# A change to a kernel

A Trainium2 kernel in raw Bass. Each change is traced through the code before it is run; then its result is given, and at the end why.

## The inputs

From the reference program:

~~~python
D_MODEL = 1024
BATCH = 1
SEQ = 256
DEPTH = 2
N_BRANCH = 4
MIX_W = 256
SGU_GROUPS = 4
SGU_CHUNK = 128
N_Q_HEADS = 4
N_KV_HEADS = 2
HEAD_DIM = 64
WINDOW = 128
ROT_DIM = HEAD_DIM // 4
ROPE_THETA = 500000.0
SHORT_CONV = 3
CONFORMER_CONV = 31
N_GROUPS = 4
EXPERTS_PER_GROUP = 4
N_EXPERTS = N_GROUPS * EXPERTS_PER_GROUP
TOP_K = 2
D_EXPERT = 256
EPS = 1e-6
IN_WIDTHS = (MIX_W, MIX_W,
             N_Q_HEADS * HEAD_DIM, N_KV_HEADS * HEAD_DIM, N_KV_HEADS * HEAD_DIM,
             MIX_W, MIX_W, MIX_W,
             MIX_W, MIX_W)
D_IN = sum(IN_WIDTHS)
kernel_name = 'hybrid_gated_branches_hier_moe'
_drawn_inputs = setup_inputs
def setup_inputs(seed: int = 0) -> dict:
    key = jax.random.key(seed)
    ks = jax.random.split(key, 32)
    L = DEPTH
    f32 = jnp.float32
    def nrm(k, shape, scale):
        return jax.random.normal(k, shape, dtype=f32) * scale
    def gain(k, shape):
        return 1.0 + nrm(k, shape, 0.02)
    return {
        'x': nrm(ks[0], (BATCH, SEQ, D_MODEL), 1.0),
        'positions': jnp.broadcast_to(jnp.arange(SEQ, dtype=jnp.int32)[None], (BATCH, SEQ)),
        'norm1_g': gain(ks[1], (L, D_MODEL)),
        'w_in': nrm(ks[2], (L, D_MODEL, D_IN), D_MODEL ** -0.5),
        'sgu_ln_g': gain(ks[3], (L, MIX_W)),
        'sgu_ln_b': nrm(ks[4], (L, MIX_W), 0.02),
        'sgu_w': nrm(ks[5], (L, SGU_GROUPS, SGU_CHUNK, SGU_CHUNK), SGU_CHUNK ** -0.5),
        'sgu_b': gain(ks[6], (L, SGU_GROUPS, SGU_CHUNK)),
        'q_norm_g': gain(ks[7], (L, HEAD_DIM)),
        'k_norm_g': gain(ks[8], (L, HEAD_DIM)),
        'sinks': nrm(ks[9], (L, N_Q_HEADS), 0.5),
        'conv3_w': nrm(ks[10], (L, SHORT_CONV, MIX_W), SHORT_CONV ** -0.5),
        'conv31_w': nrm(ks[11], (L, CONFORMER_CONV, MIX_W), CONFORMER_CONV ** -0.5),
        'conv31_b': nrm(ks[12], (L, MIX_W), 0.02),
        'cnorm_g': gain(ks[13], (L, MIX_W)),
        'cnorm_b': nrm(ks[14], (L, MIX_W), 0.02),
        'w_branch': nrm(ks[15], (L, N_BRANCH, MIX_W, D_MODEL), MIX_W ** -0.5),
        'w_gate': nrm(ks[16], (L, D_MODEL, N_BRANCH * D_MODEL), D_MODEL ** -0.5),
        'b_gate': nrm(ks[17], (L, N_BRANCH * D_MODEL), 0.02),
        'w_o': nrm(ks[18], (L, D_MODEL, D_MODEL), D_MODEL ** -0.5),
        'norm2_g': gain(ks[19], (L, D_MODEL)),
        'w_group': nrm(ks[20], (L, D_MODEL, N_GROUPS), D_MODEL ** -0.5),
        'b_group': nrm(ks[21], (L, N_GROUPS), 0.01),
        'w_expert': nrm(ks[22], (L, D_MODEL, N_EXPERTS), D_MODEL ** -0.5),
        'b_expert': nrm(ks[23], (L, N_EXPERTS), 0.01),
        'w_e_gate': nrm(ks[24], (L, N_EXPERTS, D_MODEL, D_EXPERT), D_MODEL ** -0.5),
        'w_e_up': nrm(ks[25], (L, N_EXPERTS, D_MODEL, D_EXPERT), D_MODEL ** -0.5),
        'w_e_down': nrm(ks[26], (L, N_EXPERTS, D_EXPERT, D_MODEL), D_EXPERT ** -0.5),
    }
def setup_inputs(seed=0):
    import zlib
    import numpy as np
    out = dict(_drawn_inputs(seed))
    spreads = {}
    factors = {'sgu_ln_g': 20.708,
     'sgu_ln_b': 13.836,
     'q_norm_g': 4.017,
     'k_norm_g': 6.623,
     'sinks': 69.518,
     'cnorm_g': 12.097,
     'cnorm_b': 12.986,
     'b_gate': 3.25,
     'b_group': 90.123,
     'b_expert': 20.924,
     'sgu_b': 5.951,
     'norm2_g': 3.518}
    for name, (base, spread) in spreads.items():
        noise = np.random.default_rng([zlib.crc32(name.encode()), seed]).standard_normal(out[name].shape)
        drawn = base * np.exp(spread * noise) if base else spread * noise
        out[name] = __import__('jax').numpy.asarray(drawn.astype(out[name].dtype))
    for name, factor in factors.items():
        out[name] = (out[name] * factor).astype(out[name].dtype)
    return out
~~~

## The kernel

This version passes the check below. Parts that the changes do not touch are left out, as marked.

~~~python
from contextlib import ExitStack
import numpy as np
import concourse.bass as bass
from concourse import mybir
F32 = mybir.dt.float32
F32R = mybir.dt.float32r
I32 = mybir.dt.int32
ALU = mybir.AluOpType
ACT = mybir.ActivationFunctionType
AX = mybir.AxisListType.X
P = 128
EPS = 1e-6
ROPE_THETA = 500000.0
NEG = -1.0e30
RAW = 4
PART = 4
UNIT = 2048
DMAS = 2
def trunk(nc, x_in, positions, norm1_g, w_in, sgu_ln_g, sgu_ln_b, sgu_w, sgu_b, q_norm_g, k_norm_g, sinks,
          conv3_w, conv31_w, conv31_b, cnorm_g, cnorm_b, w_branch, w_gate, b_gate, w_o,
          norm2_g, w_group, b_group, w_expert, b_expert, w_e_gate, w_e_up, w_e_down, out):
    DEPTH, D, D_IN = w_in.shape
    SEQ = x_in.shape[1]
    T = SEQ // P
    KT = D // P
    NBR, MIX = w_branch.shape[1], w_branch.shape[2]
    CT = MIX // P
    GS = sgu_w.shape[1]
    HD = q_norm_g.shape[1]
    NQ = sinks.shape[1]
    NKV = (D_IN - 7 * MIX - NQ * HD) // (2 * HD)
    NH = NQ + NKV
    ROT = HD // 4
    HALF = ROT // 2
    K3, K31 = conv3_w.shape[1], conv31_w.shape[1]
    NG = w_group.shape[2]
    NE = w_expert.shape[2]
    EPG = NE // NG
    F = w_e_gate.shape[3]
    FT = F // P
    NR = NG + NE
    assert (T, KT, CT, GS, NQ, NG, EPG, FT) == (2, 8, 2, 4, 4, 4, 4, 2) and SEQ == 256
    units_a = [("in", b, h) for b in range(4) for h in range(2)] + [("in_last", 4, h) for h in range(2)]
    GB = [0, 2, 4, 6, 1, 3, 5, 7]
# ... lines 45 to 50 left out
    NA, NM = len(units_a), len(units_m)
    assert all(n % r == 0 for n in (NA, NM) for r in (RAW, PART))
    G0, O0 = 10, 32
    GQ = [n for n, u in enumerate(units_a) if u[0] == "gate_q"]
    YU = [n for n, u in enumerate(units_a) if u[0] == "branch"]
    AHEAD = PART - 1
    def width(n, moe):
        kind = "gu" if moe else units_a[n][0]
        return UNIT // 2 if kind in ("in_last", "gate_q") else UNIT
    class At:
        def __init__(self, l, passes, moe):
            self.l, self.passes, self.moe = l, passes, moe
        def unit(self, n):
            return (self.l + 1) * NA + self.passes * NM + n if self.moe else self.l * NA + self.passes * NM + n
        def ring(self, n):
            return self.unit(n) + 1
        def slot(self, n, ring):
            return n % ring
        def landed(self, n):
            layers = self.l + 1 if self.moe else self.l
            return 16 * DMAS * (layers * (NA // RAW) + self.passes * (NM // RAW) + n // RAW + 1)
    with ExitStack() as ctx:
        def sb(name, shape, dt=F32):
            return ctx.enter_context(nc.sbuf_tensor(name, shape, dt))
        def sem(name):
            return ctx.enter_context(nc.semaphore(name))
# ... lines 77 to 105 left out
        NROW = K31 + 3 + K3
        rows = sb("rows", [NROW, MIX])
        BR = NBR * KT
# ... lines 109 to 113 left out
        ones = sb("ones", [P, P])
# ... lines 115 to 122 left out
        mhalf = sb("mhalf", [P, 16])
        warm = sb("warm", [1, 1])
        posi = sb("posi", [P, T], I32)
        cos_sin = sb("cos_sin", [P, 2, T, HALF])
        ssq = sb("ssq", [P, T])
        ssqh = sb("ssqh", [P, T, 2])
        ms1 = sb("ms1", [P, T])
        rs1 = sb("rs1", [P, T])
# ... lines 131 to 139 left out
        def take(n):
            at_small[0] += n
            return small[:, at_small[0] - n:at_small[0]]
        r1 = take(24 * T).rearrange("p (i t) -> p i t", t=T)
        r4 = take(12 * T * NG).rearrange("p (i t g) -> p i t g", t=T, g=NG)
# ... lines 145 to 152 left out
        tab = sb("tab", [P, 3, 8], I32)
        h_hi = a_hi[:, :].rearrange("p (k s) -> p k s", k=KT)
        h_lo = a_lo[:, :].rearrange("p (k s) -> p k s", k=KT)
        xt_hi = a_hi[:, :].rearrange("p (t k s) -> p t k s", t=T, k=KT)
# ... lines 157 to 186 left out
        Y_BANKS = ((4, 5), (6, 7), (4, 5), (6, 7), (1, 2), (3, 0), (4, 5), (6, 7))
        Y_AFTER = {2: 0, 3: 1, 6: 2, 7: 3}
        O_BANKS = ((1, 2), (3, 0))
        bank = [ctx.enter_context(nc.psum_tensor(f"bank{i}", [P, 512], F32)) for i in range(8)]
        landed = [sem(f"landed{i}") for i in range(RAW)]
        hi_done = sem("hi_done")
        split_done = sem("split_done")
        unit_used = sem("unit_used")
        x_loaded, pos_loaded = [sem(f"x_loaded{t}") for t in range(T)], sem("pos_loaded")
        par_g = sem("par_g")
        par_a, par_r = sem("par_a"), sem("par_r")
        pool_consts = sem("pool_consts")
        stored = sem("stored")
        dve_step = sem("dve_step")
        names = {}
        def S(name):
            if name not in names:
                names[name] = sem(name)
            return names[name]
        DVE_STEPS = 164
        class Steps:
            def __init__(self, eng, s):
                self.eng, self.s, self.n = eng, s, 0
                self.base = 0
            def at(self, base):
                self.base, self.n = base, 0
            def do(self, ins):
                ins.then_inc(self.s, 1)
                self.n += 1
                self.eng.wait_ge(self.s, self.base + self.n)
            def mark(self, ins):
                ins.then_inc(self.s, 1)
                self.n += 1
                return self.n
            def upto(self, n):
                self.eng.wait_ge(self.s, self.base + n)
        block = ctx.enter_context(nc.Block())
        @block.sync
        def _(sp):
            for t in range(T):
                sp.dma_start(x[:, t, :], x_in[0, P * t:P * t + P, :]).then_inc(x_loaded[t], 16)
            sp.dma_start(posi[:, :], positions[0].rearrange("(t p) -> p t", p=P),
                         allow_slow_non_contiguous=True).then_inc(pos_loaded, 16)
            def norm_gains(l):
                sp.dma_start(g1[:, :], norm1_g[l].rearrange("(p c) -> p c", c=KT)).then_inc(par_g, 16)
            def mixer_parameters(l):
                sp.dma_start(lng[:, :], row(sgu_ln_g, l)).then_inc(par_a, 16)
                sp.dma_start(lnb[:, :], row(sgu_ln_b, l)).then_inc(par_a, 16)
                sp.dma_start(sgw[:, :, :], sgu_w[l].rearrange("g t s -> t g s")).then_inc(par_a, 16)
                sp.dma_start(sgb[:, :], sgu_b[l]).then_inc(par_a, 16)
                sp.dma_start(qg[:, :], row(q_norm_g, l)).then_inc(par_a, 16)
                sp.dma_start(kg[:, :], row(k_norm_g, l)).then_inc(par_a, 16)
                sp.dma_start(snk[:, :], row(sinks, l)).then_inc(par_a, 16)
                r = 0
                for w, k in ((conv31_w, K31), (conv31_b, 1), (cnorm_g, 1), (cnorm_b, 1), (conv3_w, K3)):
                    src = w[l] if k > 1 else w[l].unsqueeze(0)
                    sp.dma_start(rows[r:r + k, :], src).then_inc(par_a, 16)
                    r += k
                sp.dma_start(brow[:, :], b_gate[l].rearrange("(r p) -> r p", p=P)).then_inc(par_a, 16)
            def row(w, l):
                return w[l].unsqueeze(0).to_broadcast([P, w.shape[1]])
            def router_parameters(l):
                sp.dma_start(wr[:, :, 0:NG], w_group[l].rearrange("(p c) e -> p c e", c=KT)).then_inc(par_r, 16)
                sp.dma_start(wr[:, :, NG:NR], w_expert[l].rearrange("(p c) e -> p c e", c=KT)).then_inc(par_r, 16)
                sp.dma_start(rb[0:NG, :], b_group[l].unsqueeze(1)).then_inc(par_r, 16)
                sp.dma_start(rb[NG:NR, :], b_expert[l].unsqueeze(1)).then_inc(par_r, 16)
                sp.dma_start(g2[:, :], norm2_g[l].rearrange("(p c) -> p c", c=KT)).then_inc(par_r, 16)
            def load(at, n, kind, i, h, l, e=None, table=False):
                slot = at.slot(n, RAW)
                sp.wait_ge(split_done, at.ring(n))
                if table:
                    sp.wait_ge(S("tab_ready"), l + 1)
                dst = raw[:, slot, :]
                for j in range(DMAS):
                    if kind == "in":
                        d = dst.rearrange("p (c m) -> p c m", c=4)[:, 2 * j:2 * j + 2, :]
                        s = w_in[l].rearrange("(p c) m -> p c m", c=KT)[:, 4 * h + 2 * j:4 * h + 2 * j + 2,
                                                                       512 * i:512 * i + 512]
                    elif kind == "in_last":
                        d = dst[:, 0:1024].rearrange("p (c m) -> p c m", c=4)[:, 2 * j:2 * j + 2, :]
                        s = w_in[l].rearrange("(p c) m -> p c m", c=KT)[:, 4 * h + 2 * j:4 * h + 2 * j + 2,
                                                                       512 * i:512 * i + 256]
                    elif kind == "gate":
                        d = dst.rearrange("p (c m) -> p c m", c=4)[:, 2 * j:2 * j + 2, :]
                        s = w_gate[l].rearrange("(p c) m -> p c m", c=KT)[:, 4 * h + 2 * j:4 * h + 2 * j + 2,
                                                                         512 * i:512 * i + 512]
                    elif kind == "gate_q":
                        d = dst[:, 512 * j:512 * j + 512]
                        s = w_gate[l].rearrange("(p c) m -> p c m", c=KT)[:, 2 * h + j, 512 * i:512 * i + 512]
                    elif kind == "branch":
                        d = dst.rearrange("p (r m) -> p r m", m=256)[:, 4 * j:4 * j + 4, :]
                        s = w_branch[l].rearrange("n (c p) m -> p (n c) m", p=P)[:, 4 * j:4 * j + 4, 256 * i:256 * i + 256]
                    elif kind == "out":
                        d = dst[:, 1024 * j:1024 * j + 1024]
                        s = w_o[l, P * (i + j):P * (i + j + 1), :]
                    elif kind == "gu":
                        d = dst[:, 1024 * j:1024 * j + 1024].rearrange("p (c f) -> p c f", c=4)
                        w = (w_e_gate, w_e_up)[j]
                        s = w[l, e].rearrange("(p c) f -> p c f", c=KT)[:, 4 * h:4 * h + 4, :]
                    else:
                        d = dst[:, 1024 * j:1024 * j + 1024]
                        s = w_e_down[l, e, P * j:P * j + P, :]
                    sp.dma_start(d, s).then_inc(landed[slot], 16)
            def first_units(at, l):
                for n in range(AHEAD):
                    load(at, n, *units_a[n], l)
            norm_gains(0)
            first_units(At(0, 0, False), 0)
            mixer_parameters(0)
            router_parameters(0)
            sp.wait_ge(S("tab_zero"), 1)
            for l in range(DEPTH):
                before = sp.value_load(tab[0:1, 0, 7:8], min_val=0, max_val=DEPTH * (NG + 1)) if l else 0
                at = At(l, before, False)
                for n in range(AHEAD, NA):
                    load(at, n, *units_a[n], l)
                with sp.Fori(0, NG - 1) as g:
                    at = At(l, before + g, True)
                    for n, (kind, i, h) in enumerate(units_m):
                        load(at, n, kind, i, h, l, g * EPG + i, table=n == NM - 1)
                npass = sp.value_load(tab[0:1, 0, 6:7], min_val=NG, max_val=NG + 1)
                with sp.Fori(NG - 1, npass) as p:
                    g = sp.value_load(tab[0:1, 0, bass.ds(p, 1)], min_val=0, max_val=NG - 1)
                    at = At(l, before + p, True)
                    for n, (kind, i, h) in enumerate(units_m):
                        load(at, n, kind, i, h, l, g * EPG + i)
                nxt = (l + 1) % DEPTH
                first_units(At(l + 1, before + npass, False), nxt)
                if l < DEPTH - 1:
                    sp.wait_ge(S("x_mid"), 4 * (l + 1))
# ... lines 317 to 328 left out
        def _(pool):
            k = [0]
            def step(ins):
                ins.then_inc(pool_consts, 1)
                k[0] += 1
                pool.wait_ge(pool_consts, k[0])
            g = nc.gpsimd
            step(g.memset(ones[:, :], 1.0))
            step(g.memset(ident[:, :], 0.0))
            step(g.affine_select(out=ident[:, :], in_=ident[:, :], compare_op=ALU.not_equal, fill=1.0, base=0,
                                 pattern=[[-1, P]], channel_multiplier=1))
            step(g.memset(mhalf[:, :], -0.5))
            def power(ready, dst, src, width, done, l):
                pool.wait_ge(S(ready), l + 1)
                g.tensor_tensor(dst, src, mhalf[:, 0:width], ALU.pow).then_inc(S(done), 1)
            def power1(l):
                for t in range(T):
                    pool.wait_ge(S("n1_ms"), T * l + t + 1)
                    g.tensor_tensor(rs1[:, t:t + 1], ms1[:, t:t + 1], mhalf[:, 0:1], ALU.pow).then_inc(S("n1_rs"), 1)
            power1(0)
            step(g.affine_select(out=below[:, :], in_=ones[:, :], compare_op=ALU.is_ge, fill=0.0, base=-1,
                                 pattern=[[1, P]], channel_multiplier=-1))
            step(g.affine_select(out=upto[:, :], in_=ones[:, :], compare_op=ALU.is_ge, fill=0.0, base=0,
                                 pattern=[[1, P]], channel_multiplier=-1))
            step(g.memset(amask[:, :], 0.0))
            step(g.affine_select(out=amask[:, 0:P], in_=amask[:, 0:P], compare_op=ALU.is_ge, fill=NEG, base=-1,
                                 pattern=[[1, P]], channel_multiplier=-1))
            step(g.affine_select(out=amask[:, P:2 * P], in_=amask[:, P:2 * P], compare_op=ALU.is_ge, fill=NEG, base=0,
                                 pattern=[[-1, P]], channel_multiplier=1))
            step(g.iota(iota[:, :], pattern=[[1, 512]], base=0, channel_multiplier=0,
                        allow_small_or_imprecise_dtypes=True))
            step(g.iota(icol[:, :], pattern=[[P, NG]], base=0, channel_multiplier=1,
                        allow_small_or_imprecise_dtypes=True))
            step(g.iota(widx[:, 0, :], pattern=[[-1, NG]], base=NG, channel_multiplier=0,
                        allow_small_or_imprecise_dtypes=True))
            step(g.iota(widx[:, 1, :], pattern=[[1, NG]], base=0, channel_multiplier=0,
                        allow_small_or_imprecise_dtypes=True))
            step(g.iota(widx[:, 2, :], pattern=[[1, NG]], base=1, channel_multiplier=0,
                        allow_small_or_imprecise_dtypes=True))
            step(g.memset(widx[:, 2, NG - 1:NG], 0.0))
            step(g.memset(sgsel[:, :], 1.0))
            w = MIX // GS
            step(g.affine_select(out=sgsel[:, :], in_=sgsel[:, :], compare_op=ALU.is_ge, fill=0.0, base=0,
                                 pattern=[[1, MIX]], channel_multiplier=-w))
            step(g.affine_select(out=sgsel[:, :], in_=sgsel[:, :], compare_op=ALU.is_ge, fill=0.0, base=w - 1,
                                 pattern=[[-1, MIX]], channel_multiplier=w))
            for l in range(DEPTH):
                power("v_ms", v_rs[:, :], v_ss[:, :], T, "v_rs_done", l)
                power("qk_ms", qkrs[:, :], qkss[:, :], T * NH, "qk_rs", l)
                power("n2_ms", rstd[:, :], ssq[:, :], T, "n2_rs", l)
                if l < DEPTH - 1:
                    power1(l + 1)
            pool.drain()
        @block.scalar
        def _(act):
            a = nc.scalar
            def hi(at, n):
                slot = at.slot(n, RAW)
                act.wait_ge(landed[slot], at.landed(n))
                act.wait_ge(unit_used, at.ring(n))
                w = width(n, at.moe)
                a.activation(w_hi[:, at.slot(n, PART), 0:w], raw[:, slot, 0:w], ACT.Copy).then_inc(hi_done, 1)
            def used(at, n):
                act.wait_ge(unit_used, at.unit(n) + PART + 1)
            def pass_tokens(half, slot):
                a.activation(g_hi[:, 4 * half:4 * half + 4, :], xg[:, 4 * half:4 * half + 4, bass.ds(slot, P)],
                             ACT.Copy).then_inc(S("gp_hi"), 1)
            def scale_rows(l, n, t):
                act.wait_ge(S(n + "_rs"), l + 1)
                a.activation(xn[:, t, :, :], x[:, t, :].rearrange("q (p c) -> q c p", c=KT), ACT.Identity,
                             scale=rstd[:, t:t + 1]).then_inc(S(n + "_xa"), 1)
            def square(t, h):
                a.activation(xnf[:, D * t + 512 * h:D * t + 512 * h + 512], x[:, t, 512 * h:512 * h + 512], ACT.Square,
                             accum_out=ssqh[:, t, h:h + 1]).then_inc(S("n1_ssq"), 1)
            act.wait_ge(S("ssq_zero"), 1)
            for t in range(T):
                act.wait_ge(x_loaded[t], 16)
                a.activation(xnf[:, D * t:D * t + D], x[:, t, :], ACT.Square,
                             accum_out=ssqh[:, t, 0:1]).then_inc(S("n1_ssq"), 2)
            hi(At(0, 0, False), 0)
            act.wait_ge(S("tab_zero"), 1)
            for l in range(DEPTH):
                act.wait_ge(par_g, 16 * (l + 1))
                for k in range(KT):
                    act.wait_ge(S("n1_t"), 4 * l + k % 4 + 1)
                    if k >= 4:
                        act.wait_ge(S("h_lo_done"), KT * l + k - 3)
                    a.activation(h_hi[:, k, :], bank[4 + k % 4][:, 256 * (k // 4):256 * (k // 4) + 256], ACT.Identity,
                                 scale=g1[:, k:k + 1]).then_inc(S("h_hi_done"), 1)
                before = act.value_load(tab[0:1, 0, 7:8], min_val=0, max_val=DEPTH * (NG + 1)) if l else 0
                at = At(l, before, False)
                if l == 0:
                    hi(at, 1)
                    hi(at, 2)
                    act.wait_ge(S("angles"), 1)
                    a.activation(cos_sin[:, :, :, :], rope[:, 0, 0:2, 0:2, :], ACT.Sin).then_inc(S("rope_ready"), 1)
                for n in range(AHEAD, 6):
                    hi(at, n)
                used(at, 1)
# ... lines 428 to 450 left out
                def gate(i):
                    h, n = i // NBR, i % NBR
                    used(at, GQ[3] if i == 7 else G0 + 2 * i + 1)
                    if i == 0:
                        act.wait_ge(S("cols_done"), l + 1)
                    for f in range(4):
                        if i == 6 and f == 0:
                            act.wait_ge(S("o_done"), l + 1)
                        k = 4 * h + f
                        a.activation(gates[:, h, n, f, :], bank[(2 * i + f // 2 + 1) % 4][:, 256 * (f % 2):256 * (f % 2) + 256],
                                     ACT.Sigmoid, bias=bgc[:, KT * n + k:KT * n + k + 1]).then_inc(S("gates_done"), 1)
# ... lines 462 to 482 left out
                gate(3)
                for i, b in enumerate((7, 4, 5)):
                    act.wait_ge(S("p_tp"), 3 * l + i + 1)
                    a.activation(p_t[:, 4 * i:4 * i + 4, :].rearrange("p a s -> p (a s)"), bank[b][:, :],
# ... lines 487 to 497 left out
                a.activation(d_sig[:, :, :].rearrange("p c s -> p (c s)"), d_acc[:, :, :].rearrange("p c s -> p (c s)"),
                             ACT.Square).then_inc(S("dsq_done"), 1)
                hi(at, 24)
                act.wait_ge(S("dv_done"), l + 1)
# ... lines 502 to 513 left out
                def merged_hi(k):
                    used(at, GQ[k // 2])
                    act.wait_ge(S("m_sum"), KT * l + k + 1)
                    a.activation(h_hi[:, k, :], prod[:, k % 2, 2, :], ACT.Copy).then_inc(S("m_hi_done"), 1)
                hi(at, 27)
                gate(6)
# ... lines 520 to 573 left out
                with act.Fori(0, npass) as p:
                    tile = act.value_load(tab[0:1, 1, bass.ds(p + 1, 1)], min_val=0, max_val=NG - 1)
                    PP = before + p
                    at = At(l, PP, True)
                    def silu(e):
                        act.wait_ge(unit_used, at.unit((1, 3, 6, 9)[e]) + PART + 1)
                        a.activation(sil[:, e % 2, :], bank[6 + e % 2][:, 0:F], ACT.Silu).then_inc(S("sil_done"), 1)
                    def hidden(e):
                        act.wait_ge(S("hid_tp"), EPG * PP + e + 1)
                        a.activation(hd_hi[:, e % 2, :, :].rearrange("p f s -> p (f s)"), bank[6 + e % 2][:, 0:F],
                                     ACT.Copy).then_inc(S("hd_hi_done"), 1)
                    a.activation(warm[:, 0:1], ones[0:1, 0:1], ACT.Silu)
                    hi(at, 3)
                    hi(at, 4)
# ... lines 588 to 602 left out
                    pass_tokens(1, tile * P)
                    ahead = At(l, PP + 1, True)
                    hi(ahead, 0)
                    hidden(3)
# ... lines 607 to 618 left out
        def _(dve):
            v = nc.vector
            step = Steps(dve, dve_step)
            def lo(at, n):
                slot, part = at.slot(n, RAW), at.slot(n, PART)
                dve.wait_ge(hi_done, at.unit(n) + 1)
                w = width(n, at.moe)
                v.tensor_tensor(w_lo[:, part, 0:w], raw[:, slot, 0:w], w_hi[:, part, 0:w].bitcast(F32),
                                ALU.subtract).then_inc(split_done, 1)
            def pass_low(passes, half, slot):
                dve.wait_ge(S("gp_hi"), 2 * passes + half + 1)
                k = slice(4 * half, 4 * half + 4)
                v.tensor_tensor(g_lo[:, k, :], xg[:, k, bass.ds(slot, P)], g_hi[:, k, :].bitcast(F32),
                                ALU.subtract).then_inc(S("gp_lo"), 1)
            def bc(ap, shape, axis):
                return ap.unsqueeze(axis).to_broadcast(shape)
            v.memset(ssqh[:, :, :], 0.0).then_inc(S("ssq_zero"), 1)
            v.memset(dpad[:, :, 0:K31 - 1], 0.0).then_inc(split_done, RAW)
            v.memset(bx[:, 0, 0:K3 - 1], 0.0).then_inc(unit_used, PART)
            v.memset(bx[:, 1, 0:K3 - 1], 0.0)
            v.memset(zero[:, :].bitcast(F32), 0.0).then_inc(S("zero_done"), 1)
            step.do(v.memset(tab_f[:, :, :], 0.0))
            v.tensor_copy(tab[:, :, :], tab_f[:, :, :]).then_inc(S("tab_zero"), 1)
            def rstd_input(l, n):
                dve.wait_ge(S(n + "_ssq"), T * (l + 1))
                v.tensor_scalar(ssq[:, :], ssq[:, :], 1.0 / D, EPS, ALU.mult, ALU.add).then_inc(S(n + "_ms"), 1)
            def scale_rows(l, n, t):
                dve.wait_ge(S(n + "_rs"), l + 1)
                v.tensor_scalar(xn[:, t, :, :], x[:, t, :].rearrange("q (p c) -> q c p", c=KT), rstd[:, t:t + 1], None,
                                ALU.mult).then_inc(S(n + "_xd"), 1)
            def rstd_rows(l):
                for t in range(T):
                    dve.wait_ge(S("n1_ssq"), 2 * T * l + 2 * t + 2)
                    v.tensor_scalar(ms1[:, t:t + 1], ssqh[:, t, 0:1], ssqh[:, t, 1:2], float(D * EPS), ALU.add,
                                    ALU.add).then_inc(S("n1_ms"), 1)
                for t in range(T):
                    dve.wait_ge(S("n1_rs"), T * l + t + 1)
                    v.tensor_scalar(xn[:, t, :, :], x[:, t, :].rearrange("q (p c) -> q c p", c=KT), rs1[:, t:t + 1],
                                    float(D ** 0.5), ALU.mult, ALU.mult).then_inc(S("n1_x"), 1)
            rstd_rows(0)
            lo(At(0, 0, False), 0)
            def rope_angles():
                dve.wait_ge(pos_loaded, 16)
                ang = rope[:, 0, 0:2, 0:2, :]
                cyc = rope[:, 1, 0:2, 0:2, :]
                posf = v_mu
                step.do(v.tensor_copy(posf[:, :], posi[:, :]))
                inv = [float(np.float32(ROPE_THETA ** (-2.0 * j / ROT))) for j in range(HALF)]
                for j in range(HALF):
                    step.do(v.tensor_scalar(ang[:, 1, :, j], posf[:, :], inv[j], None, ALU.mult))
                step.do(v.tensor_scalar(cyc[:, 1], ang[:, 1], float(np.float32(1 / (2 * np.pi))), None, ALU.mult))
                step.do(v.tensor_scalar(cyc[:, 0], cyc[:, 1], 0.25, None, ALU.add))
                big = float(1.5 * 2 ** 23)
                step.do(v.tensor_scalar(cyc, cyc, big, None, ALU.add))
                step.do(v.tensor_scalar(cyc, cyc, big, None, ALU.subtract))
                step.do(v.tensor_copy(ang[:, 0], ang[:, 1]))
                c1 = 6.28125
                c2 = float(np.float32(np.floor((2 * np.pi - c1) * 2 ** 20) / 2 ** 20))
                c3 = float(np.float32(2 * np.pi - c1 - c2))
                for c in (c1, c2, c3):
                    step.do(v.scalar_tensor_tensor(out=ang, in0=cyc, scalar=-c, in1=ang, op0=ALU.mult, op1=ALU.add))
                step.do(v.tensor_scalar(ang[:, 0], ang[:, 0], float(np.float32(np.pi / 2)), None, ALU.add))
                pi = float(np.float32(3.1415925))
                v.tensor_scalar(ang, ang, pi, -pi, ALU.min, ALU.max).then_inc(S("angles"), 1)
            def first_tables():
                dve.wait_ge(pool_consts, 18)
                for i in range(3):
                    step.do(v.tensor_copy(tab_f[:, i, 0:NG], widx[:, 1, :]))
            for l in range(DEPTH):
                for k in range(KT):
                    dve.wait_ge(S("h_hi_done"), KT * l + k + 1)
                    v.scalar_tensor_tensor(out=h_lo[:, k, :], in0=bank[4 + k % 4][:, 256 * (k // 4):256 * (k // 4) + 256],
                                           scalar=g1[:, k:k + 1], in1=h_hi[:, k, :].bitcast(F32),
                                           op0=ALU.mult, op1=ALU.subtract).then_inc(S("h_lo_done"), 1)
                before = dve.value_load(tab[0:1, 0, 7:8], min_val=0, max_val=DEPTH * (NG + 1)) if l else 0
                at = At(l, before, False)
                if l == 0:
                    lo(at, 1)
                    lo(at, 2)
                    rope_angles()
                    first_tables()
                    n_first = step.n
                step.at(n_first + DVE_STEPS * l)
                lo(at, 3)
                lo(at, 4)
                lo(at, 5)
                dve.wait_ge(S("sgw_tp"), l + 1)
                v.tensor_tensor(sgw_t[:, :, :], bank[4][:, :].rearrange("p (g t) -> p g t", g=GS),
                                bc(upto[:, :], [P, GS, P], 1), ALU.mult).then_inc(S("sgw_done"), 1)
                dve.wait_ge(S("cols_tp"), l + 1)
                v.tensor_copy(pcols[:, :], bank[5][:, 0:CT * NROW + BR]).then_inc(S("cols_done"), 1)
                dve.wait_ge(S("win_act"), 7 * l + 2)
                step.do(v.tensor_scalar(v_mu[:, :], v_mu[:, :], -1.0 / MIX, None, ALU.mult))
# ... lines 712 to 747 left out
                cs, sn = (bc(cos_sin[:, i, :, :], [P, T, NH, HALF], 2) for i in range(2))
                for i, (aa, bb) in enumerate(((x1, cs), (x2, sn), (x2, cs), (x1, sn))):
                    step.do(v.tensor_tensor(rope[:, i], aa, bb, ALU.mult))
                step.do(v.tensor_tensor(x1, rope[:, 0], rope[:, 1], ALU.subtract))
                v.tensor_tensor(x2, rope[:, 2], rope[:, 3], ALU.add).then_inc(S("qk_done"), 1)
                lo(at, 11)
                used = lambda n: dve.wait_ge(unit_used, at.unit(n) + PART + 1)
                used(7)
                dve.wait_ge(S("win_act"), 7 * l + 6)
# ... lines 757 to 855 left out
                def merged_low(k):
                    dve.wait_ge(S("m_hi_done"), KT * l + k + 1)
                    v.tensor_tensor(h_lo[:, k, :], prod[:, k % 2, 2, :], h_hi[:, k, :].bitcast(F32),
                                    ALU.subtract).then_inc(S("m_lo_done"), 1)
# ... lines 860 to 933 left out
                def first_max(dst, val, m, i):
                    step.do(v.tensor_reduce(m, val, AX, ALU.max))
                    step.do(v.tensor_tensor(dst, val, b4(m), ALU.is_equal))
                    step.do(v.tensor_tensor(dst, dst, wi(0), ALU.mult))
                    step.do(v.tensor_reduce(r1[:, i, :], dst, AX, ALU.max))
                    step.do(v.tensor_tensor(dst, dst, b4(r1[:, i, :]), ALU.is_equal))
# ... lines 940 to 1014 left out
                with dve.Fori(0, npass) as p:
# ... lines 1016 to 1018 left out
                    PP = before + p
                    at = At(l, PP, True)
                    cwf2 = cwt.rearrange("p q e -> p (q e)")
                    def hidden(e):
                        dve.wait_ge(S("sil_done"), EPG * PP + e + 1)
                        v.scalar_tensor_tensor(out=hid[:, e % 2, :], in0=sil[:, e % 2, :],
                                               scalar=cwf2[:, bass.ds(cw * EPG + e, 1)], in1=bank[6 + e % 2][:, F:2 * F],
                                               op0=ALU.mult, op1=ALU.mult).then_inc(S("hid_done"), 1)
                    def hidden_lo(e):
                        dve.wait_ge(S("hd_hi_done"), EPG * PP + e + 1)
                        v.tensor_tensor(hd_lo[:, e % 2, :, :].rearrange("p f s -> p (f s)"), bank[6 + e % 2][:, 0:F],
                                        hd_hi[:, e % 2, :, :].rearrange("p f s -> p (f s)").bitcast(F32),
                                        ALU.subtract).then_inc(S("hd_lo_done"), 1)
# ... lines 1032 to 1049 left out
                    hidden_lo(3)
                    ahead = At(l, PP + 1, True)
                    lo(ahead, 0)
                    lo(ahead, 1)
# ... lines 1054 to 1071 left out
        def _(pe):
            mm = nc.tensor.matmul
            tp = nc.tensor.transpose
            def ready(at, n):
                pe.wait_ge(split_done, at.unit(n) + RAW + 1)
            def three(ps, a2, b2, first, last, shared=False):
                mm(ps, a2[0], b2[0], start=first, stop=False, skip_group_check=shared)
                mm(ps, a2[1], b2[0], start=False, stop=False, skip_group_check=shared)
                return mm(ps, a2[0], b2[1], start=False, stop=last, skip_group_check=shared)
            def parts(at, n, shape, **kw):
                s = at.slot(n, PART)
                return [w[:, s, :].rearrange(shape, **kw) for w in (w_hi, w_lo)]
            def both(pair, *ix):
                return [w[(slice(None),) + ix] for w in pair]
            def keep_warm(b, n):
                for _ in range(n):
                    mm(bank[b][:, 0:P], ones[:, :], ones[:, :], start=True, stop=True)
            H = [h_hi, h_lo]
            pe.wait_ge(pool_consts, 3)
            pe.wait_ge(S("zero_done"), 1)
            pe.wait_ge(S("tab_zero"), 1)
            for l in range(DEPTH):
                keep_warm(4, 16 if l else 14)
                for t in range(T):
                    pe.wait_ge(S("n1_x"), T * l + t + 1)
                    for k in (0, 4, 1, 5, 2, 6, 3, 7):
                        c = 256 * (k // 4) + P * t
                        last = tp(bank[4 + k % 4][:, c:c + P], xn[:, t, k, :], ident[:, :])
                        if t == T - 1 and k >= 4:
                            last.then_inc(S("n1_t"), 1)
                before = pe.value_load(tab[0:1, 0, 7:8], min_val=0, max_val=DEPTH * (NG + 1)) if l else 0
                at = At(l, before, False)
                def parameter_columns():
                    if l == 0:
                        pe.wait_ge(pool_consts, 18)
                    pe.wait_ge(par_a, 16 * 13 * (l + 1))
                    for g in range(GS):
                        last = tp(bank[4][:, P * g:P * g + P], sgw[:, g, :], ident[:, :])
                    last.then_inc(S("sgw_tp"), 1)
                    for c in range(CT):
                        last = tp(bank[5][:, NROW * c:NROW * c + NROW], rows[:, P * c:P * c + P], ident[0:NROW, 0:NROW])
                    last = tp(bank[5][:, CT * NROW:CT * NROW + BR], brow[:, :], ident[0:BR, 0:BR])
                    last.then_inc(S("cols_tp"), 1)
                def tokens(job, b2, k, t, first, last, col=0, n=512, shared=False):
                    return three(bank[job][:, col:col + n], both(H, k, slice(P * t, P * t + P)), b2, first, last, shared)
                def channels(job, wp, k, kk, f, first, last):
                    fb = f % 2
                    return three(bank[job][:, 256 * fb:256 * fb + 256], both(wp, kk, slice(P * f, P * f + P)),
                                 both(H, k), first and fb == 0, last, True)
                for b in range(4):
                    for h in range(2):
                        n = 2 * b + h
                        if h == 0 and b >= 2:
                            pe.wait_ge(S("win_act"), 7 * l + 2 * (b - 1))
                        if n == 2:
                            parameter_columns()
                        ready(at, n)
                        wp = parts(at, n, "p (c m) -> p c m", c=4)
                        for kk in range(4):
                            k = 4 * h + kk
                            fi, la = k == 0, k == KT - 1
                            if b == 0:
                                pe.wait_ge(S("h_lo_done"), KT * l + k + 1)
                                for f in range(2):
                                    channels(0, wp, k, kk, f, fi, la)
                                for t in range(T):
                                    last = tokens(1, both(wp, kk, slice(256, 512)), k, t, fi and t == 0, la,
                                                  256 * t, 256, True)
                            elif b == 1:
                                for t in range(T):
                                    last = tokens(2 + t, both(wp, kk), k, t, fi, la)
                            else:
                                for f in range(4):
                                    last = channels(2 * (b % 2) + f // 2, wp, k, kk, f, fi, la)
                        last.then_inc(unit_used, 1)
                pe.wait_ge(S("win_act"), 7 * l + 5)
                for h in range(2):
                    ready(at, 8 + h)
                    wp = [w[:, 0:4, :] for w in parts(at, 8 + h, "p (c m) -> p c m", c=8)]
                    for kk in range(4):
                        for f in range(2):
                            last = channels(0, wp, 4 * h + kk, kk, f, h == 0 and kk == 0, 4 * h + kk == KT - 1)
                    last.then_inc(unit_used, 1)
                def gate_free(b, i):
                    if b == 0 and i == 0:
                        pe.wait_ge(S("win_act"), 7 * l + 6)
                    elif b == 0:
                        pe.wait_ge(S("win_dve"), 2 * l + 1)
                    elif b == 1 and i == 0:
                        pe.wait_ge(S("win_dve"), 2 * l + 2)
                    elif b == 1:
                        pe.wait_ge(S("win_act"), 7 * l + 7)
                    else:
                        pe.wait_ge(S("gates_done"), 32 * l + 4 * (b - 2) + 2 * i + 2)
                def gate_unit(b, n, k0, tiles):
                    ready(at, n)
                    wp = parts(at, n, "p (c m) -> p c m", c=4)
                    for kk in range(tiles):
                        k = k0 + kk
                        for f in range(4):
                            if k == 0 and f % 2 == 0:
                                gate_free(b, f // 2)
                            last = channels((2 * b + f // 2 + 1) % 4, wp, k, kk, f, k == 0, k == KT - 1)
                    last.then_inc(unit_used, 1)
                def gate_block(b):
                    for h in range(2):
                        gate_unit(b, G0 + 2 * b + h, 4 * h, 4)
# ... lines 1179 to 1187 left out
                def score(ps, h, tq, tk):
                    r = slice(HD * (h // 2), HD * (h // 2) + HD)
                    return mm(ps, qk_t[r, tq, P * (h % 2):P * (h % 2) + P], qk_t[r, tk, 2 * P:3 * P], start=True, stop=True)
                pe.wait_ge(S("sgw_done"), l + 1)
                pe.wait_ge(S("cols_done"), l + 1)
# ... lines 1193 to 1205 left out
                for c in range(CT):
                    for t in range(T):
                        o = slice(SEQ * c + P * t, SEQ * c + P * t + P)
                        mm(bank[7][:, o], sgsel[:, P * c:P * c + P], sgb[:, :], start=True, stop=False,
                           skip_group_check=True)
                        for j in range(2):
                            g = 2 * c + j
                            last = mm(bank[7][64 * j:64 * j + 64, o], v_n[:, t, 64 * g:64 * g + 64], sgw_t[:, g, :],
                                      start=False, stop=True, skip_group_check=True)
                last.then_inc(S("z_done"), 1)
                gate_block(2)
# ... lines 1217 to 1230 left out
                for c in range(CT):
                    last = mm(bank[4][:, 0:SEQ], ones[:, :], d_acc[:, c, :], start=c == 0, stop=c == CT - 1)
                last.then_inc(S("dsum_done"), 1)
                for h in range(NQ):
                    kv, r = h // 2, slice(64 * (h % 2), 64 * (h % 2) + 64)
                    vv = lambda t: qkv[:, t, (NH + kv) * HD:(NH + kv + 1) * HD]
                    o = SEQ * (h // 2)
                    mm(bank[6][r, o:o + P], vv(0), p_t[:, h, :], start=True, stop=True)
                    mm(bank[6][r, o + P:o + 2 * P], vv(0), p_t[:, 4 + 2 * h, :], start=True, stop=False)
                    last = mm(bank[6][r, o + P:o + 2 * P], vv(1), p_t[:, 5 + 2 * h, :], start=False, stop=True)
                last.then_inc(S("o_done"), 1)
                gate_unit(5, G0 + 10, 0, 4)
# ... lines 1243 to 1247 left out
                Y = [y_hi, y_lo]
                def branch_slice(k):
# ... lines 1250 to 1262 left out
                    for n in range(NBR):
# ... lines 1264 to 1267 left out
                        if n == 1:
                            last.then_inc(S("y_a"), 1)
                    last.then_inc(unit_used if k % 2 else S("y_b"), 1)
                gate_unit(6, G0 + 12, 0, 4)
                branch_slice(0)
# ... lines 1273 to 1280 left out
                def project(k, t, h):
                    wp = parts(at, O0 + k // 2, "p (c m) -> p c m", c=2)
                    return three(bank[O_BANKS[t][h]][:, :], both(H, k, slice(P * t, P * t + P)),
                                 both(wp, k % 2, slice(512 * h, 512 * h + 512)), k == 0, k == KT - 1)
                def project_half(t, k):
                    if t == 0:
                        pe.wait_ge(S("m_lo_done"), KT * l + k + 1)
                        ready(at, O0 + k // 2)
                    for h in range(2):
                        last = project(k, t, h)
                    return last
# ... lines 1292 to 1295 left out
                for k in range(4):
                    last = project_half(1, k)
                    if k % 2:
                        last.then_inc(unit_used, 1)
                for k in range(6, KT):
                    last = project_half(0, k)
                last.then_inc(S("o_half"), 1)
                for h in range(2):
                    for k in range(4, KT):
                        last = project(k, 1, h)
                        if h == 1 and k % 2:
                            last.then_inc(unit_used, 1)
                    if h == 0:
                        last.then_inc(S("o_part"), 1)
# ... lines 1310 to 1331 left out
                mm(bank[2][:, 2 * NG:3 * NG], ones[:, :], r4[:, 3, 0, :], start=True, stop=False)
                mm(bank[2][:, 2 * NG:3 * NG], ones[:, :], r4[:, 3, 1, :], start=False, stop=True).then_inc(S("rank_done"), 1)
                pe.wait_ge(S("sel_done"), T * (l + 1))
                pe.wait_ge(S("xt_lo_done"), T * (l + 1))
# ... lines 1336 to 1357 left out
                last.then_inc(S("cw_done"), 1)
                def scatter(final=False):
                    for i in range(4):
                        t, h = i // 2, i % 2
                        if final and i == 2:
                            last.then_inc(S("scat_half"), 1)
                        for zz in (z_hi, z_lo):
                            last = mm(bank[i][:, :], sel_t[:, P * t:P * t + P], zz[:, 512 * h:512 * h + 512],
                                      start=False, stop=zz is z_lo, skip_group_check=True)
                    last.then_inc(S("scattered"), 1)
                npass = pe.value_load(tab[0:1, 0, 6:7], min_val=NG, max_val=NG + 1)
                with pe.Fori(0, npass) as p:
                    PP = before + p
                    at = At(l, PP, True)
                    G = [g_hi, g_lo]
                    HD_ = [hd_hi, hd_lo]
                    def gate_up(e, h, n):
                        if e == 0:
                            pe.wait_ge(S("gp_lo"), 2 * (PP + l) + h + 1)
                        ready(at, n)
                        wp = parts(at, n, "p (w c f) -> p w c f", w=2, c=4)
                        for c in range(4):
                            k = 4 * h + c
                            last = three(bank[6 + e % 2][:, :].rearrange("p (w f) -> p w f", w=2), both(G, k),
                                         [w[:, :, c, :] for w in wp], k == 0, k == KT - 1)
                        last.then_inc(unit_used, 1)
                    def hidden_tp(e):
                        pe.wait_ge(S("hid_done"), EPG * PP + e + 1)
                        for f in range(FT):
                            last = tp(bank[6 + e % 2][:, P * f:P * f + P], hid[:, e % 2, P * f:P * f + P], ident[:, :])
                        last.then_inc(S("hid_tp"), 1)
                    def down(e, n):
                        ready(at, n)
                        pe.wait_ge(S("hd_lo_done"), EPG * PP + e + 1)
                        wp = parts(at, n, "p (c m) -> p c m", c=FT)
                        for h in range(2):
                            if e == EPG - 1 and h == 1:
                                last.then_inc(S("y_bank"), 1)
                            for f in range(FT):
                                last = three(bank[4 + h][:, :], both(HD_, e % 2, f), both(wp, f, slice(512 * h, 512 * h + 512)),
                                             e == 0 and f == 0, e == EPG - 1 and f == FT - 1)
                        last.then_inc(unit_used, 1)
                    gate_up(0, 0, 0)
                    gate_up(0, 1, 1)
# ... lines 1402 to 1419 left out
_INS = ['x', 'positions', 'norm1_g', 'w_in', 'sgu_ln_g', 'sgu_ln_b', 'sgu_w', 'sgu_b', 'q_norm_g', 'k_norm_g', 'sinks',
        'conv3_w', 'conv31_w', 'conv31_b', 'cnorm_g', 'cnorm_b', 'w_branch', 'w_gate', 'b_gate', 'w_o',
        'norm2_g', 'w_group', 'b_group', 'w_expert', 'b_expert', 'w_e_gate', 'w_e_up', 'w_e_down']
def kernel(**inputs):
# ... lines 1424 to 1427 left out
    for name in _INS:
        a = np.ascontiguousarray(inputs[name])
        arrays[f"in_{name}"] = a
        args.append(nc.dram_tensor(f"in_{name}", a.shape, mybir.dt.from_np(a.dtype), kind="ExternalInput").ap())
    args.append(nc.dram_tensor("out_x", inputs["x"].shape, F32, kind="ExternalOutput").ap())
# ... lines 1433 to 1436 left out
~~~

## The check

Each version is built for the chip and then run in the instruction-level simulator with its race detector on. The run must end, and the outputs must be finite and agree with the reference within bounds. A version can fail by a data race, a semaphore race, a deadlock, NaN or inf, wrong values, a read of memory that it has not written, or a refusal by the build. The simulator fills memory that was never written with NaN and refuses most reads of bytes that still belong to an earlier tile. The race detector takes semaphore waits and drains, with what follows from them, as order. Queue order serves between TensorE's matmuls and transposes, except in the row-tile case below; on another engine it does not order a compute instruction's write after an earlier compute instruction's read, whatever the distance. It also counts as data races, when nothing orders them, two engines on one PSUM bank and 32-partition quadrant, reads included; two matmuls from different row tiles of one tiling mode into one bank and quadrant; and two Pool instructions in which different Q7 cores both read or both write the same 16 partitions, the cores being counted from each operand's start partition. A wait on an engine's compute instruction covers its earlier compute instructions. Most reads of SBUF or PSUM bytes last written under another tensor's name are refused, padding included.

## Change 1, to the kernel above

~~~diff
--- before.py
+++ after.py
@@ -225,8 +225,6 @@
         def _(sp):
             for t in range(T):
                 sp.dma_start(x[:, t, :], x_in[0, P * t:P * t + P, :]).then_inc(x_loaded[t], 16)
-            sp.dma_start(posi[:, :], positions[0].rearrange("(t p) -> p t", p=P),
-                         allow_slow_non_contiguous=True).then_inc(pos_loaded, 16)
             def norm_gains(l):
                 sp.dma_start(g1[:, :], norm1_g[l].rearrange("(p c) -> p c", c=KT)).then_inc(par_g, 16)
             def mixer_parameters(l):
@@ -287,11 +285,14 @@
                         d = dst[:, 1024 * j:1024 * j + 1024]
                         s = w_e_down[l, e, P * j:P * j + P, :]
                     sp.dma_start(d, s).then_inc(landed[slot], 16)
-            def first_units(at, l):
-                for n in range(AHEAD):
+            def first_units(at, l, n0=0):
+                for n in range(n0, AHEAD):
                     load(at, n, *units_a[n], l)
+            load(At(0, 0, False), 0, *units_a[0], 0)
             norm_gains(0)
-            first_units(At(0, 0, False), 0)
+            first_units(At(0, 0, False), 0, 1)
+            sp.dma_start(posi[:, :], positions[0].rearrange("(t p) -> p t", p=P),
+                         allow_slow_non_contiguous=True).then_inc(pos_loaded, 16)
             mixer_parameters(0)
             router_parameters(0)
             sp.wait_ge(S("tab_zero"), 1)
@@ -401,6 +402,7 @@
                 a.activation(xnf[:, D * t + 512 * h:D * t + 512 * h + 512], x[:, t, 512 * h:512 * h + 512], ACT.Square,
                              accum_out=ssqh[:, t, h:h + 1]).then_inc(S("n1_ssq"), 1)
             act.wait_ge(S("ssq_zero"), 1)
+            a.activation(warm[:, 0:1], ssqh[0:1, 0, 0:1], ACT.Square)
             for t in range(T):
                 act.wait_ge(x_loaded[t], 16)
                 a.activation(xnf[:, D * t:D * t + D], x[:, t, :], ACT.Square,
@@ -656,7 +658,6 @@
                     v.tensor_scalar(xn[:, t, :, :], x[:, t, :].rearrange("q (p c) -> q c p", c=KT), rs1[:, t:t + 1],
                                     float(D ** 0.5), ALU.mult, ALU.mult).then_inc(S("n1_x"), 1)
             rstd_rows(0)
-            lo(At(0, 0, False), 0)
             def rope_angles():
                 dve.wait_ge(pos_loaded, 16)
                 ang = rope[:, 0, 0:2, 0:2, :]
@@ -690,6 +691,8 @@
                     v.scalar_tensor_tensor(out=h_lo[:, k, :], in0=bank[4 + k % 4][:, 256 * (k // 4):256 * (k // 4) + 256],
                                            scalar=g1[:, k:k + 1], in1=h_hi[:, k, :].bitcast(F32),
                                            op0=ALU.mult, op1=ALU.subtract).then_inc(S("h_lo_done"), 1)
+                    if l == 0 and k == 3:
+                        lo(At(0, 0, False), 0)
                 before = dve.value_load(tab[0:1, 0, 7:8], min_val=0, max_val=DEPTH * (NG + 1)) if l else 0
                 at = At(l, before, False)
                 if l == 0:
@@ -1099,6 +1102,8 @@
                         last = tp(bank[4 + k % 4][:, c:c + P], xn[:, t, k, :], ident[:, :])
                         if t == T - 1 and k >= 4:
                             last.then_inc(S("n1_t"), 1)
+                if l == 0:
+                    keep_warm(3, 6)
                 before = pe.value_load(tab[0:1, 0, 7:8], min_val=0, max_val=DEPTH * (NG + 1)) if l else 0
                 at = At(l, before, False)
                 def parameter_columns():
@@ -1118,6 +1123,27 @@
                     fb = f % 2
                     return three(bank[job][:, 256 * fb:256 * fb + 256], both(wp, kk, slice(P * f, P * f + P)),
                                  both(H, k), first and fb == 0, last, True)
+                def first_products(at, n, h, wp):
+                    ks = [4 * h + kk for kk in range(4)]
+                    pe.wait_ge(hi_done, at.unit(n) + 1)
+                    for kk, k in enumerate(ks):
+                        pe.wait_ge(S("h_lo_done"), KT * l + k + 1)
+                        for hp in H:
+                            for f in range(2):
+                                mm(bank[0][:, 256 * f:256 * f + 256], wp[0][:, kk, P * f:P * f + P], hp[:, k, :],
+                                   start=k == 0 and f == 0 and hp is h_hi, stop=False, skip_group_check=True)
+                            for t in range(T):
+                                mm(bank[1][:, 256 * t:256 * t + 256], hp[:, k, P * t:P * t + P], wp[0][:, kk, 256:512],
+                                   start=k == 0 and t == 0 and hp is h_hi, stop=False, skip_group_check=True)
+                    ready(at, n)
+                    for kk, k in enumerate(ks):
+                        for f in range(2):
+                            mm(bank[0][:, 256 * f:256 * f + 256], wp[1][:, kk, P * f:P * f + P], h_hi[:, k, :],
+                               start=False, stop=k == KT - 1, skip_group_check=True)
+                        for t in range(T):
+                            last = mm(bank[1][:, 256 * t:256 * t + 256], h_hi[:, k, P * t:P * t + P], wp[1][:, kk, 256:512],
+                                      start=False, stop=k == KT - 1, skip_group_check=True)
+                    return last
                 for b in range(4):
                     for h in range(2):
                         n = 2 * b + h
@@ -1125,8 +1151,11 @@
                             pe.wait_ge(S("win_act"), 7 * l + 2 * (b - 1))
                         if n == 2:
                             parameter_columns()
+                        wp = parts(at, n, "p (c m) -> p c m", c=4)
+                        if l == 0 and b == 0:
+                            first_products(at, n, h, wp).then_inc(unit_used, 1)
+                            continue
                         ready(at, n)
-                        wp = parts(at, n, "p (c m) -> p c m", c=4)
                         for kk in range(4):
                             k = 4 * h + kk
                             fi, la = k == 0, k == KT - 1
~~~

### Trace

1. The hunks, in order.
- SP: the `posi` DMA (`pos_loaded`) leaves the top.
- SP: `first_units` gains `n0`. The order becomes unit 0, `g1`, units 1 and 2, `posi`. Touches `raw` slots 0 to 2, `landed`, `split_done`, `par_g`.
- ACT: a new Square reads `ssqh[0:1, 0, 0:1]` and writes `warm`.
- DVE: `lo(At(0,0,False), 0)` leaves its place after `rstd_rows(0)`.
- DVE: the same `lo` comes after the `h_lo` op of k = 3, layer 0. Touches `w_lo` part 0, `hi_done`, `split_done`.
- PE: `keep_warm(3, 6)` writes `bank[3][:, 0:128]` in layer 0.
- PE: `first_products` writes banks 0 and 1, reads `w_hi`, `w_lo`, `h_hi`, `h_lo`.
- PE: layer 0, b = 0 calls it for units 0 and 1 and increments `unit_used`.

2. SP order. Does the moved first `load` block anything? It waits `split_done >= ring(0) = 1`. That comes from `v.memset(dpad...).then_inc(split_done, RAW)`, the second DVE instruction, which has no wait before it. Units 1 and 2 wait for 2 and 3, met by the same value 4. The `g1` and `posi` DMAs therefore issue without depending on any `lo`. `rope_angles` keeps `dve.wait_ge(pos_loaded, 16)` and ACT keeps `act.wait_ge(par_g, 16 * (l + 1))`. Each `landed[slot]` still gets two DMAs per unit, and `landed(0)` = 16·2·1 = 32. Later calls use `n0=0` as before. Closed.

3. The ACT warm-up, read side against DVE. It follows `act.wait_ge(S("ssq_zero"), 1)`, and `v.memset(ssqh[:, :, :], 0.0).then_inc(S("ssq_zero"), 1)` writes those bytes under the name `ssqh`. The value is 0.0 and its square is finite. One partition, fp32, SBUF in and out: legal for ScalarE.

4. The ACT warm-up, neighbours on the same engine. The new instruction reads `ssqh[0:1, 0, 0:1]` and carries no `then_inc`. The next ACT instruction, at t = 0, is `a.activation(xnf[:, 0:D], x[:, 0, :], ACT.Square, accum_out=ssqh[:, t, 0:1])`. With t = 0 it writes `ssqh[:, 0, 0:1]`, which holds partition 0, element 0, the four bytes just read. Does anything order the write after the read? Between them stands only `act.wait_ge(x_loaded[t], 16)`. That semaphore is incremented by the `x` DMA, the first instruction on SP, which waits on nothing from ACT. No drain lies between them, and no semaphore follows from the warm-up's completion. The check states that on an engine other than TensorE queue order does not order a compute instruction's write after an earlier compute instruction's read, whatever the distance. The pair is a write after read on ScalarE with no edge, in every schedule. This is a data race on `ssqh`.

5. The write to `warm`. The later writer is `a.activation(warm[:, 0:1], ones[0:1, 0:1], ACT.Silu)` in the expert loop. In between, ACT waits on `n1_t`, which follows from `n1_x`, `n1_rs`, `n1_ms` and `n1_ssq`, an increment by a later ACT instruction. A wait on an engine's compute instruction covers its earlier compute instructions, so the two writes are ordered.

6. The moved `lo(0)`. The wait that travels with it is `dve.wait_ge(hi_done, at.unit(0) + 1)` = 1. ACT issues `hi(At(0,0,False), 0)` before its layer loop; it needs `landed[0] >= 32` and `unit_used >= 1`, the latter from the memset that adds PART = 4. Can a cycle form? ACT k = 0..3 needs `n1_t` 1..4, which needs `rstd_rows(0)` only. DVE runs `h_lo` k = 0..3, then `lo(0)` with `hi_done` already reachable. ACT k = 4 waits `h_lo_done >= 1`, k = 7 waits for 4; both are given before `lo(0)`. `split_done` still goes 4, 5 (unit 0), 6, 7 (units 1, 2, after the k loop), so `ready(at, 0)` = 5 and `ready(at, 1)` = 6 name the same producers. Without the early wait, the `h_lo` ops still hold their own `h_hi_done` waits. No deadlock, and no count changes meaning.

7. `keep_warm(3, 6)`. It reads `ones`, covered by `pe.wait_ge(pool_consts, 3)`. ACT and DVE at that time read `bank[4 + k % 4]`, banks 4 to 7, so bank 3 has no second engine. The next printed write is `tokens(2 + t, ...)` at b = 1, t = 1, with `start=fi` true at k = 0, which clears the bits and overwrites all 512 columns; queue order serves on TensorE and all are full 128-row matmuls. The readers of bank 3 are partly in left-out lines; those printed wait on `unit_used`.

8. `first_products`, waits. n = 0: `hi_done >= 1` covers `w_hi` part 0. `h_lo_done >= k + 1` for k = 0..3 covers `h_lo[k]`, and `h_hi[k]` through DVE's `h_hi_done` wait. `ready` at 5 comes before the first read of `wp[1]`. n = 1: `hi_done >= 2` comes from `hi(at, 1)` after ACT's k loop, which needs nothing from PE beyond `n1_t`. k = 4..7 wait for 5..8, then `ready` at 6. `hi_done` is incremented only by ACT Copies in order. `unit_used` goes 4, 5, 6, once per unit on the last matmul, as before; the Trainium skill, "TensorE: Matmul & The Clock Gate", states that matmuls complete in program order.

9. `first_products`, accumulation. Bank 0: the only `start=True` is k = 0, f = 0, `h_hi`. The Trainium skill, "PSUM — Partial Sum Buffer", says this clears the written-bits of the whole bank on the quadrants written, here all four. The f = 1 matmul then finds columns 256..511 clear and overwrites; the `h_lo` pass adds. Bank 1 behaves alike with t = 0 and t = 1. Terms per k: w_hi·h_hi, w_hi·h_lo, w_lo·h_hi, the same three that `three` gave in both `channels` and `tokens`. Shapes: `wp[0][:, kk, ...]` from `[128, 4, 512]`; bank 0 takes a 128-column stationary and `hp[:, k, :]` of 256 columns into 256 columns; bank 1 takes 128 tokens against columns 256:512. `stop` is true only at k = 7 in the `w_lo` pass, once per region. Only the order of fp32 sums changes.

10. Weighing. The SP reorder, the moved `lo`, the warm matmuls and `first_products` each close on a quoted wait, and no new memory is allocated. The one open fault is step 4: the warm-up's read of `ssqh[0, 0, 0]` and the `accum_out` write of the next Square share ScalarE's queue and nothing else. It is among the first compute instructions of the kernel and is present on every schedule. The forecast is a data race on `ssqh`.

Verdict before the run: it fails with a data race (chance of passing: 10 in 100).

### Result

The version failed with a data race.

~~~text
RaceCondition: Single-core race (core 0)
WRITE(ssqh) without proper synchronization with prior op READ(ssqh) which is Activation instruction #1, but this WRITE is only synchronized with Activation instructions through #0.
Prior Instruction I-1058 : ACT Activation wait:S[ssq_zero]>=1 out=[dt.float32@warm_set:[[1, 1], [1, 1]]] in=[dt.float32@ssqh_set:[[4, 1], [1, 1]], 0, 1, 0] func=ActivationFunctionType.Square 
Current Instruction I-1060 : ACT Activation out=[dt.float32@xn_set:[[2048, 128], [1, 1024]], dt.float32@ssqh_set:[[4, 128], [1, 1]]] in=[dt.float32@x_set:[[2048, 128], [1, 1024]], 0, 1, 0] func=ActivationFunctionType.Square  update:S[n1_ssq]+=2
~~~

## Trying a fix

Step 4 found it: I-1058 is the warm-up READ(ssqh), Activation #1, and I-1060 is the t = 0 Square's accum_out WRITE, synchronized only through #0. The repair needs different source bytes; `ssqh[0:1, 0, 1:2]` is zeroed too, and the first Squares never write it.

~~~diff
--- before.py
+++ after.py
@@ -403,5 +403,5 @@
                              accum_out=ssqh[:, t, h:h + 1]).then_inc(S("n1_ssq"), 1)
             act.wait_ge(S("ssq_zero"), 1)
-            a.activation(warm[:, 0:1], ssqh[0:1, 0, 0:1], ACT.Square)
+            a.activation(warm[:, 0:1], ssqh[0:1, 0, 1:2], ACT.Square)
             for t in range(T):
                 act.wait_ge(x_loaded[t], 16)
~~~

The warm-up now shares no bytes with either `accum_out` column, so no order is needed there. The printed writer of column 1, `square`, likely runs only at a layer's end, after waits that follow from `n1_ssq`. No count or space changes. The remaining risk is a second fault in `first_products`, the moved `lo`, or a left-out use of `warm`; the printed waits and bank order support a pass. Chance of passing: 88 in 100.

The patched version passed the check.

The run confirms the cure: the warm-up keeps its place and its `ssq_zero` wait, but no longer reads bytes that the first Squares write. No order is added and no part of the change is given up. Different source bytes were not the only repair: a semaphore wait on the warm-up's completion, placed before the first Square, would have ordered the pair. The pass covers the hunks together, not each alone, and the version was not run on a chip. The forecast guessed where `square` is called; those calls are left out. No other printed place needs mending.

## Why change 1 failed

The deciding rule is the check's: outside TensorE, queue order does not order a compute instruction's write after an earlier compute instruction's read, whatever the distance. In the kernel before the change the same `accum_out` write had no earlier ACT read of `ssqh` in front of it, and `ssq_zero` ordered it after the memset.

By the printed lines only the checker objects: whichever value the racing read sees goes into `warm`, which no printed line reads, and the `ssqh` write is unaffected by a read. A chip run: not run.

The trace in hindsight. The forecast was right, and step 4 decided it. Step 5 names the expert loop's Silu as the later writer of `warm` without saying that left-out ACT lines may write it sooner; those lines all come after the same first `n1_t` wait. Step 7 rested partly on left-out readers of bank 3 and said so. The patched version keeps the SP reorder, the moved `lo`, `keep_warm(3, 6)` and `first_products` unchanged, so its pass bears out the conclusions of steps 2 and 6 to 9 for the simulator, that doubt included. No second fault was named, and none showed.

To carry over. When a compute instruction is added to the queue of an engine other than TensorE in raw Bass, check its input against the later compute instructions' writes of that engine, `accum_out` included: where the bytes overlap and no semaphore wait or drain orders the write after the read, the race detector reports a race.
